# A change to a kernel

A Trainium2 kernel in raw Bass. Each change is traced through the code before it is run; then its result is given, and at the end why.

## The inputs

From the reference program:

~~~python
D_MODEL = 1024
BATCH = 1
SEQ = 256
DEPTH = 1
N_MEM = 256
SC_WIDTH = D_MODEL
SC_KERNEL = 3
CF_WIDTH = D_MODEL
CF_KERNEL = 31
XA_HEADS = 4
XA_HEAD_DIM = D_MODEL // XA_HEADS
PEER_HEADS = 8
PEER_NKEYS = 128
PEER_TOPK = 16
PEER_QDIM = 256
PEER_HALF = PEER_QDIM // 2
PEER_EXPERTS = PEER_NKEYS * PEER_NKEYS
PEER_CHUNK = 128
IN_COLS = 3 * SC_WIDTH + 2 * CF_WIDTH + 2 * D_MODEL
EPS = 1e-6
N_HEADS_A = 8
N_KV_A = 2
HEAD_DIM_A = 64
WINDOW = 128
BLOCK = 128
N_HEADS_B = 8
QK_NOPE = 64
QK_ROPE = 32
V_DIM_B = 64
Q_LORA = 256
KV_LORA = 128
ROPE_THETA = 10000.0
D_FF = 4 * D_MODEL
WIDTH_A = N_HEADS_A * HEAD_DIM_A
WIDTH_B = N_HEADS_B * V_DIM_B
KV_WIDTH_A = N_KV_A * HEAD_DIM_A
Q_HEAD_B = QK_NOPE + QK_ROPE
KV_HEAD_B = QK_NOPE + V_DIM_B
SPLITS = (D_MODEL, D_MODEL, WIDTH_A, KV_WIDTH_A, KV_WIDTH_A, Q_LORA, KV_LORA, QK_ROPE)
D_IN = int(sum(SPLITS))
SPLIT_IDX = tuple(int(i) for i in np.cumsum(SPLITS)[:-1])
_drawn_inputs = setup_inputs
def setup_inputs(seed=0):
    out = dict(first_inputs(seed))
    for name, value in second_inputs(seed + 1).items():
        if name != "x":
            out[name + "_2"] = value
    return out
def setup_inputs(seed=0):
    import zlib
    import numpy as np
    out = dict(_drawn_inputs(seed))
    spreads = {}
    factors = {'cf_b_pw1': 2.769,
     'cf_ln_g': 2.745,
     'cf_ln_b': 2.704,
     'norm_xa_g': 5.932,
     'norm_mem_g': 4.809,
     'q_a_norm_2': 7.439,
     'kv_a_norm_2': 4.657,
     'post_norm_mix_2': 3.743,
     'pre_norm_mlp_2': 12.825,
     'post_norm_mlp_2': 16.539,
     'sinks_2': 5.993}
    for name, (base, spread) in spreads.items():
        noise = np.random.default_rng([zlib.crc32(name.encode()), seed]).standard_normal(out[name].shape)
        drawn = base * np.exp(spread * noise) if base else spread * noise
        out[name] = __import__('jax').numpy.asarray(drawn.astype(out[name].dtype))
    for name, factor in factors.items():
        out[name] = (out[name] * factor).astype(out[name].dtype)
    return out
~~~

## The kernel

This version passes the check below. Parts that the changes do not touch are left out, as marked.

~~~python
from contextlib import ExitStack
import concourse.bass as bass
from concourse import mybir
F32, F32R, BF16 = mybir.dt.float32, mybir.dt.float32r, mybir.dt.bfloat16
I32, U32 = mybir.dt.int32, mybir.dt.uint32
ALU = mybir.AluOpType
ACT = mybir.ActivationFunctionType
AX = mybir.AxisListType.X
P = 128
SEQ = 256
D = 1024
DT = D // P
NC = SEQ // P
EPS = 1e-6
SCK, CFK = 3, 31
XH, XHD = 4, 256
PH, NKEYS, TOPK = 8, 128, 16
HA, HDA, KVA = 8, 64, 2
HB, NOPE, ROPE = 8, 64, 32
QHB, KVHB = NOPE + ROPE, 128
FF = 4096
RING, SLOT = 3, 2048
LEAD = 2
PAIRS = PH // 2
SEEN = 3 * P
ROWS_EARLY, ROWS_LATE = 5, 11
GROUP = 4
DIAGS = 8
# ... lines 29 to 53 left out
GATE_TILES = {16: (11, 12), 17: (13, 14), 18: (15,), **{i: (i - 5,) for i in range(5, 16)}}
def gate_tile(t):
    return ("ga", "gb")[t // DT], t % DT
def plan():
    p, split = [], {}
    def add(weight, blocks, name, per, engine, first=0):
        for n, b in enumerate(blocks):
            p.append((weight, b, [(name, first + n * per + j) for j in range(per)], engine))
    def other(name, n, engine, first=0):
        p.append((None, 0, [(name, first + i) for i in range(n)], engine))
# ... lines 64 to 79 left out
    add("w_xo", range(4), "xo", 2, "dve")
    for pair in range(PAIRS):
        add("w_peer_q", [2 * pair, 2 * pair + 1], "pq", 2, "act", 4 * pair)
        other("score", NC, "act", NC * pair)
        if pair == 0:
            other("htok", 4, "act")
    p.append(("w_in_2_tail", 0, [("ckv", 0), ("kr", 0)], "act"))
    add("w_in_2", [11], "cq", 2, "act")
    other("kv_square", 1, "act")
    p.append(("w_in_2", 10, [("ka", 0), ("va", 0), ("va", 1)], "act"))
    other("q_square", 1, "act")
    add("w_in_2", [8], "qa", 2, "act")
    split["vb", 3] = "w_kv_b_2", 0
    split["qb", HB - 1] = "w_q_b_2", 0
    for i in range(HA + HB + 3):
        if i >= 3:
            other(("apv", "bpv")[(i - 3) // HA], 1, "dve", (i - 3) % HA)
        if i == 0:
            add("w_in_2", [9], "qa", 2, "act", 2)
        elif i == 1:
            p.append(("w_kv_b_2", 0, [("kn", h) for h in range(HB)], "act"))
        elif i == 2:
            other("vb", 4, "act")
        elif i == 3:
            other("krot", 1, "dve")
            p.append(("w_q_b_2", 0, [("qb", h) for h in range(HB // 2)], "act"))
        elif i == 4:
            other("qb", HB // 2, "act", HB // 2)
        elif i in ROTATED:
            other("qrot", 2, "dve", ROTATED[i])
        for t in GATE_TILES.get(i, ()):
            if t % 2 == 0:
                split[gate_tile(t + 1)] = "w_in_2", t // 2
                p.append(("w_in_2", t // 2, [gate_tile(t)], "act"))
            else:
                p.append((None, 0, [gate_tile(t)], "act"))
    add("w_o_a_2", range(2), "oa", 4, "dve")
    add("w_o_b_2", range(2), "ob", 4, "dve")
# ... lines 118 to 122 left out
PLAN, SECOND_OF = plan()
LOADS = [(weight, b) for weight, b, _, _ in PLAN if weight]
LOAD_AT = {key: i for i, key in enumerate(LOADS)}
TILES = [(name, i, engine) for _, _, tiles, engine in PLAN for name, i in tiles]
TILE_AT = {(name, i): t for t, (name, i, _) in enumerate(TILES)}
LOAD_OF = {tile: LOAD_AT[weight, b] for weight, b, tiles, _ in PLAN if weight for tile in tiles}
LOAD_OF.update((tile, LOAD_AT[key]) for tile, key in SECOND_OF.items())
LAST_TILE = [max(TILE_AT[tile] for tile in LOAD_OF if LOAD_OF[tile] == i) for i in range(len(LOADS))]
FREE_ORDER = []
_seen = {"act": 0, "dve": 0}
for _, _, _e in TILES:
    _seen[_e] += 1
    FREE_ORDER.append((_e, _seen[_e]))
BEFORE_GATHERS = LOAD_OF["pq", 15]
DVE_BUSY = ([("w_in", b) for b in (*range(12), *range(20, 28))]
            + [("w_kv", b) for b in range(4, 8)] + [("cf_w_pw2", b) for b in range(2)]
# ... lines 139 to 147 stand in the diff
    WHOLE_USE[_i] = 1 + sum(WHOLE_SLOT[_j] == _at for _j in WHOLE[:_n])
    OCCUPANT[_at] = _i
def slots_of(i):
    first = (i - (BEFORE_GATHERS - RING + 1)) % RING
    return i % RING, RING + 2 * first, RING + 2 * first + 1
LO_BY, HI_COUNT, RAW_COUNT = [], [], []
_seen = {"dve": 0, "pool": 0}
for _i in range(len(LOADS)):
    HI_COUNT.append(_i + 1 - sum(_j <= _i for _j in WHOLE))
    RAW_COUNT.append(sum(_j % RING == _i % RING and _j not in WHOLE for _j in range(_i + 1)))
    if _i in WHOLE:
# ... lines 159 to 162 left out
    LO_BY.append((_e, _seen[_e]))
NORMS = [("mix", 8), ("mem", 8), ("ln_mean", 8), ("ln_var", 8), ("xa", 8), ("peer", 8), ("post_mix", 8), ("mlp", 8), ("post_mlp", 8)]
SQUARES = [(name, k) for name, k in NORMS if name != "ln_mean"]
ROOTS = [name for name, _ in NORMS if name != "ln_mean"]
NORM_AT = {name: i for i, (name, _) in enumerate(NORMS)}
NORMED = {}
_n = 0
for _name, _k in NORMS:
    if _name not in ("ln_mean", "xa", "mlp"):
        _n += _k
# ... lines 173 to 179 stand in the diff
_n = 0
for _name, (_k, _, _, _) in SPLITS.items():
    _n += _k
    SPLIT_ENDS[_name] = _n
SCALED = ("xa", "mlp")
def square_count(name, k):
    return sum(n for _, n in SQUARES[:ROOTS.index(name)]) + k + 1
def split_count(name, k):
    return SPLIT_ENDS[name] - SPLITS[name][0] + k + 1
UNITS = [("x", h) for h in range(XH)] + [("a", h) for h in range(HA)] + [("b", h) for h in range(HB)]
PV_TILES = {"a": "apv", "b": "bpv"}
U2 = NC * SEQ
def two_blocks(nc, T):
    ctx = ExitStack()
    with ctx:
# ... lines 195 to 198 left out
        W = DT * SEQ
        CFW, CXW = CFK - 1 + SEQ, SCK - 1 + SEQ
# ... lines 201 to 237 left out
        raw = sb("raw", RING * SLOT)
        w_hi = sb("w_hi", RING * SLOT, F32R)
        w_lo = sb("w_lo", RING * SLOT, F32R)
        x_hi_b, x_lo_b = sb("x_hi_b", W, F32R), sb("x_lo_b", W, F32R)
        (rows_early, scores, q_peer, cand, top_v, top_i, top_f, fin_v, fin_i, part_i, part_f, pick, expert, gates,
         gsum, stage, pre, gel, weight) = shared(
            ("rows_early", ROWS_EARLY * 2 * D, F32), ("scores", NC * PAIRS * 4 * NKEYS, F32), ("q_peer", 8 * SEQ, F32),
# ... lines 245 to 248 left out
        x_hi = [sb("x_hi_a", W, F32R), x_hi_b]
        x_lo = [sb("x_lo_a", W, F32R), x_lo_b]
# ... lines 251 to 258 left out
        square_gains, diag = h_norm[:, 0:D], h_norm[:, D:D + DIAGS * P]
# ... lines 260 to 268 left out
        def h_tile(k):
            return squares[:].rearrange("p (c t s) -> p t c s", c=NC, t=DT)[:, k]
        def by_chunk(tile):
            return tile.rearrange("p (c s) -> p c s", c=NC)
        late_places = list(range(RING))
        for load in range(BEFORE_GATHERS - RING + 1, BEFORE_GATHERS + 1):
            late_places += [RING + load % RING, 2 * RING + load % RING]
        late_places += [3 * RING, 3 * RING + 1]
        def expert_rows(k):
            if k < ROWS_EARLY:
                return rows_early[:, k * 2 * D:(k + 1) * 2 * D]
            at = late_places[k - ROWS_EARLY]
# ... lines 281 to 292 left out
        x_hi.append(hid_hi)
        x_lo.append(hid_lo)
# ... lines 295 to 304 left out
        def k_of(name, lo=0, hi=None):
            at = CONST_AT[name]
            n = dict(CONSTS)[name]
            return const[:, at + lo:at + (n if hi is None else hi)]
        ident = k_of("ident")
        def ct(buf, i, width=SEQ):
            return buf[:, i * width:(i + 1) * width]
        def acc(name, i, width=SEQ):
            return ACC[TILE_AT[name, i] % 4][:, 0:width]
        raw_landed = [sem(f"raw_landed{i}") for i in range(RING)]
        whole_landed = [sem(f"whole_landed{i}") for i in range(SLOTS)]
        w_hi_ready = sem("w_hi_ready")
        w_lo_ready = {"dve": sem("w_lo_by_dve"), "pool": sem("w_lo_by_pool")}
        x_hi_ready = sem("x_hi_ready")
        x_lo_ready = sem("x_lo_ready")
# ... lines 320 to 328 left out
        acc_ready = sem("acc_ready")
# ... lines 330 to 362 left out
        rows_free = sem("rows_free")
# ... lines 364 to 372 left out
        h_ready = sem("h_ready")
# ... lines 374 to 378 left out
        def done(ins, s, n=1):
            ins.then_inc(s, n)
            key = id(s)
            counts[key] = counts.get(key, 0) + n
            return s, counts[key]
        def wait_drained(eng, name, i):
            engine, n = FREE_ORDER[TILE_AT[name, i]]
            eng.wait_ge(acc_freed[engine], n)
        def wait_tile(eng, name, i):
            eng.wait_ge(acc_ready, TILE_AT[name, i] + 1)
        def ring(buf, i):
            words = T[LOADS[i][0]].shape[2]
            return buf[:, (i % RING) * SLOT:(i % RING) * SLOT + words]
        def wait_halves_free(eng, i):
# ... lines 393 to 399 stand in the diff
            api.tensor_tensor(ring(w_lo, i), ring(raw, i), ring(w_hi, i).bitcast(F32),
                              ALU.subtract).then_inc(w_lo_ready[LO_BY[i][0]], 1)
        def whole(i):
            at = late_places[WHOLE_SLOT[i]] * 2 * D
            return rows_late[:, at:at + T[LOADS[i][0]].shape[2]]
        block = ctx.enter_context(nc.Block())
        @block.sync
        def _(sp):
            sp.dma_start(x_res[:].rearrange("p (t s) -> p t s", t=DT),
                         T["x_t"].rearrange("(t p) s -> p t s", p=P)).then_inc(x_landed, 16)
            def load(i):
                name, b = LOADS[i]
                if i >= RING and i - RING not in WHOLE:
                    engine, n = LO_BY[i - RING]
                    sp.wait_ge(w_lo_ready[engine], n)
                elif i - RING in WHOLE:
                    sp.wait_ge(acc_ready, LAST_TILE[OCCUPANT[i % RING]] + 1)
                sp.dma_start(ring(raw, i), T[name][b]).then_inc(raw_landed[i % RING], 16)
# ... lines 418 to 427 stand in the diff
            load(1)
            sp.dma_start(const[:], T["consts"]).then_inc(const_landed, 16)
            sp.dma_start(mem_raw.rearrange("p (t s) -> p t s", t=DT),
                         T["mem_t"].rearrange("(t p) s -> p t s", p=P)).then_inc(mem_landed, 16)
            sp.dma_start(pos_i, T["positions_2"].to_broadcast([P, SEQ])).then_inc(pos_landed, 16)
            sp.dma_start(pos_ci[:], T["positions_col"]).then_inc(pos_landed, 16)
            sp.dma_start(subkeys[:].rearrange("p (a n) -> p a n", a=2), T["subkeys_t"].rearrange("a c n -> c a n")).then_inc(subkeys_landed, 16)
            for i in range(2, BEFORE_GATHERS + 1):
                load(i)
            for i in WHOLE:
                load_whole(i)
            for i in range(WHOLE.stop, len(LOADS)):
                load(i)
            for half in range(2):
                tiles = slice(half * DT // 2, (half + 1) * DT // 2)
                sp.wait_ge(residual_added, DT + tiles.stop)
                sp.dma_start(T["out_t"].rearrange("(t p) s -> p t s", p=P)[:, tiles],
                             x_res[:].rearrange("p (t s) -> p t s", t=DT)[:, tiles]).then_inc(out_stored, 16)
            sp.wait_ge(out_stored, 32)
        @block.gpsimd
        def _(pool):
# ... lines 449 to 458 left out
            def subtract_to(last):
                while n_lo[0] <= min(last, len(LOADS) - 1):
                    if n_lo[0] not in WHOLE and LO_BY[n_lo[0]][0] == "pool":
                        w_lo_split(pool, g, n_lo[0])
                    n_lo[0] += 1
            subtract_to(BEFORE_GATHERS)
            def gathers(head, stage_at, first=False):
                if not first:
                    g.tensor_copy(stage_at, expert[:, bass.ds(head * TOPK, TOPK)]).then_inc(staged, 1)
                    pool.wait_ge(staged, head)
                for k in range(TOPK):
                    if first:
                        if k == ROWS_EARLY:
                            for load in range(BEFORE_GATHERS - RING + 1, BEFORE_GATHERS + 1):
                                engine, n = LO_BY[load]
                                pool.wait_ge(w_lo_ready[engine], n)
                        elif k >= ROWS_EARLY + RING and (k - ROWS_EARLY - RING) % 2 == 0:
                            step = min((k - ROWS_EARLY - RING) // 2, RING - 1)
                            pool.wait_ge(acc_ready, LAST_TILE[BEFORE_GATHERS - RING + 1 + step] + 1)
                    else:
                        pool.wait_ge(rows_free, head * TOPK + (k + 1 - TOPK + DIAGS))
# ... lines 480 to 484 left out
            gathers(0, expert, first=True)
# ... lines 486 to 498 left out
            subtract_to(len(LOADS))
        @block.tensor
        def _(pe):
# ... lines 502 to 515 left out
            def whole_slot(name, b):
                i = LOAD_AT[name, b]
                pe.wait_ge(whole_landed[WHOLE_SLOT[i]], 16 * WHOLE_USE[i])
                return whole(i)
            def linear_whole(name, which, wname, b, cols, lo=0, rows=P):
                w = whole_slot(wname, b)
                for j, i in enumerate(which):
                    out = open_tile(name, i)
                    for k in range(DT):
                        at = k * cols + lo + j * P
                        pe.wait_ge(h_ready, DT + k + 1)
                        mm = nc.tensor.matmul(by_chunk(out[0:rows, 0:SEQ]), w[:, at:at + rows], h_tile(k),
                                              start=(k == 0), stop=(k == DT - 1))
                    mm.then_inc(acc_ready, 1)
            def halves(x, k, cols=slice(0, SEQ)):
                _, pair, first, _ = SPLITS[x]
                pe.wait_ge(x_lo_ready, split_count(x, k))
                return ct(x_hi[pair], first + k)[:, cols], ct(x_lo[pair], first + k)[:, cols]
            def three(out, stationary, moving, first, last):
                (s_hi, s_lo), (m_hi, m_lo) = stationary, moving
                nc.tensor.matmul(out, s_hi, m_hi, start=first, stop=False)
                nc.tensor.matmul(out, s_hi, m_lo, start=False, stop=False)
                return nc.tensor.matmul(out, s_lo, m_hi, start=False, stop=last)
            def linear(name, which, wname, b, x, kt, cols, lo=0, rows=P, first_k=0, after=None):
                w = slot(wname, b)
                for j, i in enumerate(which):
                    out = open_tile(name, i)
                    for k in range(kt):
                        at = k * cols + lo + j * P
                        mm = three(out[0:rows, 0:SEQ], [half[:, at:at + rows] for half in w],
                                   halves(x, first_k + k), k == 0, k == kt - 1)
                    mm.then_inc(acc_ready, 1)
                    if after is not None:
                        after(i)
            def layer(name, wname, x, after=None):
                for b in range(4):
                    linear(name, range(2 * b, 2 * b + 2), wname, b, x, DT, 256, after=after)
            def stat(name, ready, src=squares, ones=mean_d, only=None):
                n = NORM_AT[name]
                kt = NORMS[n][1]
                for k in range(kt) if only is None else only:
                    if k == 0 and n >= 1 and NORMS[n - 1][0] == "ln_mean":
                        pe.wait_ge(centred, DT)
                    elif k == 0 and n >= 1:
                        pe.wait_ge(rooted, ROOTS.index(NORMS[n - 1][0]) + 1)
                    ready(k)
                    mm = nc.tensor.matmul(STAT[:, 0:SEQ], ones[:], ct(src, k), start=(k == 0), stop=(k == kt - 1))
# ... lines 563 to 573 left out
            def attend_memory():
                for i in range(XH + 3):
# ... lines 576 to 593 left out
                    if i >= 3:
# ... lines 595 to 602 left out
                        mm.then_inc(acc_ready, 1)
# ... lines 604 to 624 left out
            def sum_values(u):
# ... lines 626 to 636 left out
                nc.tensor.matmul(out[r, P:SEQ], values[:, row + at:row + at + width], pt[:, SEQ:SEEN],
                                 start=False, stop=True).then_inc(acc_ready, 1)
# ... lines 639 to 645 left out
            for b in range(4):
                for name, first in (("c", 4), ("x", 8), ("b", 0)):
                    linear(name, range(2 * b, 2 * b + 2), "w_in", first + b, "h1", DT, 256)
            for name, first in (("gsc", 20), ("gcf", 24)):
                for b in range(4):
                    linear(name, range(2 * b, 2 * b + 2), "w_in", first + b, "h1", DT, 256)
            for b in range(4):
                w = slot("w_kv", 4 + b)
                for c in range(NC):
# ... lines 655 to 658 left out
                    mm.then_inc(acc_ready, 1)
            layer("k", "w_kv", "mem")
            stat("ln_mean", lambda k: pe.wait_ge(cf_ready, k + 1), cf_acc)
            for b in range(4):
                linear("sc", range(2 * b, 2 * b + 2), "sc_w_out", b, "sc", DT, 256)
# ... lines 664 to 671 left out
            layer("xo", "w_xo", "o", after=stat_after("peer"))
            for pair in range(PAIRS):
                for b in (2 * pair, 2 * pair + 1):
                    linear("pq", range(2 * b, 2 * b + 2), "w_peer_q", b, "peer", DT, 256)
                if pair == 0:
                    pe.wait_ge(subkeys_landed, 16)
                wait_drained(pe, "pq", 4 * pair + 3)
                for c in range(NC):
                    out = open_tile("score", NC * pair + c)
                    for j in range(4):
                        mm = nc.tensor.matmul(out[:, j * P:(j + 1) * P], ct(q_peer, (4 * pair + j) % 8)[:, c * P:(c + 1) * P],
                                              subkeys[:, (j % 2) * NKEYS:(j % 2 + 1) * NKEYS], start=True, stop=True)
                    mm.then_inc(acc_ready, 1)
                for n in range(4 if pair == 0 else 0):
# ... lines 686 to 690 left out
                    mm.then_inc(acc_ready, 1)
# ... lines 692 to 696 left out
            def add_rows(c, j, last=False):
                for k in range(TOPK):
                    pe.wait_ge(diag_ready, j * TOPK + (k + 1))
                    for t in range(DT):
                        mm = nc.tensor.matmul(ct(Y_ACC[c][t // 4], t % 4, P),
                                              expert_rows(k)[:, D + t * P:D + (t + 1) * P], ct(diag, k % DIAGS, P),
# ... lines 703 to 705 left out
                    mm.then_inc(y_ready if last and k == TOPK - 1 else rows_free, 1)
# ... lines 707 to 716 left out
            pe.sem_inc(rows_free, DIAGS)
            bracket(0, True)
            with pe.Fori(0, PH) as j:
# ... lines 720 to 722 left out
            add_rows(1, PH)
            add_rows(1, PH + 1)
            x_stats(0)
            with pe.Fori(PH + 2, 2 * PH - 1) as j:
                add_rows(1, j)
            add_rows(1, 2 * PH - 1, last=True)
# ... lines 729 to 731 left out
            def lora_stat(name, kt, ones, first):
                out = open_tile(name, 0)
                for k in range(kt):
                    pe.wait_ge(lora_squared, first + k + 1)
                    mm = nc.tensor.matmul(out[:, 0:SEQ], ones[:], ct(lora_squares, first + k),
                                          start=(k == 0), stop=(k == kt - 1))
                mm.then_inc(acc_ready, 1)
            def latent_keys():
                w = whole_slot("w_kv_b_2", 0)
                pe.wait_ge(lora_normed, 1)
                for h in range(HB):
                    out = open_tile("kn", h)
                    nc.tensor.matmul(out[0:NOPE, 0:SEQ], w[:, h * KVHB:h * KVHB + NOPE], c_kv[:],
                                     start=True, stop=True).then_inc(acc_ready, 1)
            def latent_values():
                w = whole_slot("w_kv_b_2", 0)
                for c in range(NC):
                    for part in range(2):
                        out = open_tile("vb", 2 * c + part)
                        nc.tensor.matmul(out[:, :], c_kv[:, c * P:(c + 1) * P], w[:, part * 512:(part + 1) * 512],
                                         start=True, stop=True).then_inc(acc_ready, 1)
            def latent_queries(heads):
                w = whole_slot("w_q_b_2", 0)
                for h in heads:
                    out = open_tile("qb", h)
# ... lines 757 to 761 left out
                    mm.then_inc(acc_ready, 1)
            def beside_attention(i):
                if i == 0:
                    linear_whole("qa", range(2, 4), "w_in_2", 9, 256)
                elif i == 1:
                    latent_keys()
                elif i == 2:
                    latent_values()
                elif i == 3:
                    wait_drained(pe, "kr", 0)
                    out = open_tile("krot", 0)
                    nc.tensor.matmul(out[0:QHB, 0:SEQ], rot, k_r[NOPE:QHB, :], start=True, stop=True).then_inc(acc_ready, 1)
                    latent_queries(range(HB // 2))
                elif i == 4:
                    latent_queries(range(HB // 2, HB))
                elif i in ROTATED:
                    for h in (ROTATED[i], ROTATED[i] + 1):
                        out = open_tile("qrot", h)
                        wait_drained(pe, "qb", h)
                        nc.tensor.matmul(out[0:QHB, 0:SEQ], rot, ct(q_b, h)[NOPE:QHB, :],
# ... lines 782 to 788 stand in the diff
            lora_stat("kv_square", 1, mean_kv, 0)
            linear_whole("ka", range(1), "w_in_2", 10, 256)
            w = whole_slot("w_in_2", 10)
            for c in range(NC):
                out = open_tile("va", c)
                for k in range(DT):
                    mm = nc.tensor.matmul(out[:, 0:P], h_piece(c, k), w[:, k * 256 + P:(k + 1) * 256],
                                          start=(k == 0), stop=(k == DT - 1))
                mm.then_inc(acc_ready, 1)
            lora_stat("q_square", 2, mean_q, 1)
            linear_whole("qa", range(2), "w_in_2", 8, 256)
            for i in range(HA + HB + 3):
                u = XH + i
                if i < HA + HB:
                    if i == 0:
                        wait_drained(pe, "qa", 0)
                    elif i == 2:
                        wait_drained(pe, "qa", 1)
                    elif i == 4:
                        wait_drained(pe, "qa", 3)
                    elif i >= HA:
# ... lines 810 to 818 left out
            for name, wname in (("oa", "w_o_a_2"), ("ob", "w_o_b_2")):
                for b in range(2):
                    linear(name, range(4 * b, 4 * b + 4), wname, b, name, 4, 512)
            layer("wo", "w_out_2", "wo", after=stat_after("post_mix"))
            for half in range(2):
                for b in range(8):
                    if (half, b) == (0, 1):
                        stat_sq("mlp")
                    linear("up", range(FH * half + 2 * b, FH * half + 2 * b + 2), "w_up_2", 8 * half + b, "mlp", DT, 256)
                for b in range(8):
                    linear("down", [8 * half + b], "w_down_2", 2 * b + half, f"hid{half}", FH, P,
                           after=None if half == 0 else lambda i: stat_after("post_mlp")(i - 8))
            assert tile[0] == len(TILES)
        @block.scalar
        def _(act):
            s = nc.scalar
            def square(name, ready, src):
                for k in range(dict(NORMS)[name]):
                    square_tile(name, k, ready, src)
            def square_tile(name, k, ready, src):
                if k == 0 and ROOTS.index(name):
# ... lines 840 to 851 stand in the diff
            n_hi = [0]
            def ahead(name, i):
                if (name, i) in LOAD_OF:
                    at = LOAD_OF[name, i]
                    if at not in WHOLE:
                        round_to(min(at + LEAD, BEFORE_GATHERS) if at <= BEFORE_GATHERS else at + LEAD)
            def round_to(last):
                while n_hi[0] <= min(last, len(LOADS) - 1):
                    i = n_hi[0]
                    n_hi[0] += 1
                    if i in WHOLE:
                        continue
                    act.wait_ge(raw_landed[i % RING], 16 * RAW_COUNT[i])
                    wait_halves_free(act, i)
                    s.activation(ring(w_hi, i), ring(raw, i), ACT.Copy).then_inc(w_hi_ready, 1)
            def normed_tile(norm_name):
                first = NORMED[norm_name] - dict(NORMS)[norm_name]
                return lambda k: act.wait_ge(normed, first + k + 1)
# ... lines 870 to 880 left out
            def drain(name, i, out, func=ACT.Copy, width=SEQ, bias=None, rows=slice(0, P)):
                ahead(name, i)
# ... lines 883 to 885 left out
            def softmax_memory():
                for i in range(XH + 1):
                    if i < XH:
# ... lines 889 to 891 left out
                        for c in range(NC):
                            at = NC * (i % 2) + c
                            s.activation(ct(probs, at), ct(SCORE[i % 2], c), ACT.Exp, bias=neg_max[:, at:at + 1],
                                         scale=XHD ** -0.5, accum_out=row_sum[:, at:at + 1]).then_inc(s_exp, 1)
                    if i >= 1:
# ... lines 897 to 900 left out
                        s.activation(ct(probs_t, u % 2, U2), TRANS[u % 2][:, :], ACT.Copy).then_inc(pt_copied, 1)
# ... lines 902 to 912 left out
            def normalise(u):
                act.wait_ge(inverse_ready, u - XH + 1)
                for c in range(NC):
                    at = NC * (u % 2) + c
                    p_c = seen(probs, u)[:, SEEN_BY[c]]
                    ins = s.activation(p_c, p_c, ACT.Copy, scale=row_inv[:, at:at + 1])
                ins.then_inc(p_ready, 1)
            def copy_transposed(u):
# ... lines 921 to 924 left out
                s.activation(seen(seen_t, u), TRANS[u % 2][:, 0:SEEN], ACT.Copy).then_inc(pt_copied, 1)
# ... lines 926 to 928 left out
            round_to(0)
            root("mix")
            split_all("h1", normed_tile("mix"), h_norm)
            round_to(1)
            for b in range(4):
                for i in range(2 * b, 2 * b + 2):
                    drain("g", i, ct(sig, i), ACT.Sigmoid, bias=v("cf_b_pw1", 8 + i))
                ahead("a", 2 * b)
# ... lines 937 to 939 left out
                elif b == 1:
                    root("mem")
                elif b == 2:
# ... lines 943 to 946 left out
            for b in range(4):
                for i in range(2 * b, 2 * b + 2):
                    drain("c", i, ct(c_buf, i))
                ahead("x", 2 * b)
                ahead("b", 2 * b)
# ... lines 952 to 955 left out
            for b in range(4):
                for c in range(NC):
                    i = NC * b + c
                    drain("v", i, v_mem[:, c * D + b * 256:c * D + (b + 1) * 256], width=256)
                    split_hi("sc", i, drained_tile("b"), ct(c_buf, i))
# ... lines 961 to 964 left out
            for b in range(2):
                ahead("sc", 2 * b)
            root("ln_var")
            for i in range(8):
                normed_tile("ln_var")(i)
                s.activation(ct(cf_acc, i), ct(sig, i), ACT.Sigmoid, bias=v("cf_ln_b", i)).then_inc(ln_sig, 1)
                if i % 2:
                    split_hi("pw", i - 1, lambda k: act.wait_ge(ln_out, k + 1), ct(sig, i - 1))
                    split_hi("pw", i, lambda k: act.wait_ge(ln_out, k + 1), ct(sig, i))
                if i == 3:
                    ahead("sc", 4)
            ahead("sc", 6)
            for i in range(8):
                ahead("pw", i)
                split_hi("merge", i, lambda k: act.wait_ge(merged, k + 1), ct(gate_sc, i))
            for i in range(8):
                ahead("mix", i)
                square_tile("xa", i, drained_tile("mix"), x_res)
                split_hi("xa", i, lambda k: None, ct(x_res, i), scale=v("norm_xa_g", i))
            root("xa")
            for i in range(8):
                ahead("q", i)
            softmax_memory()
            split_all("o", drained_tile("xpv", lambda k: k // 2), o_x)
            for i in range(8):
                ahead("xo", i)
                square_tile("peer", i, drained_tile("xo"), x_res)
            root("peer")
            split_all("peer", normed_tile("peer"), h_norm)
# ... lines 994 to 997 left out
            for pair in range(PAIRS):
                for i in range(4 * pair, 4 * pair + 4):
                    drain("pq", i, ct(q_peer, i % 8))
                for c in range(NC):
                    drain("score", NC * pair + c, ct(scores, c * PAIRS + pair, 512), width=512)
                for i in range(4 if pair == 0 else 0):
                    drain("htok", i, h_tok[:, i * 512:(i + 1) * 512], width=512)
                if pair == PAIRS - 2:
                    exp_gates(0)
            def head(g_, side, groups=None):
                for q, (lo, hi) in enumerate(groups or [(at, at + GROUP) for at in range(0, TOPK, GROUP)]):
                    act.wait_ge(dotted, g_ * TOPK + hi)
                    s.activation(gel[:, lo:hi], pre[:, side * TOPK + lo:side * TOPK + hi], ACT.Gelu).then_inc(gelu_done, 1)
                    act.wait_ge(weight_ready, g_ * (TOPK // GROUP) + (q + 1))
                    for k in range(lo, hi):
                        act.wait_ge(rows_free, g_ * TOPK + (k + 1))
                        s.activation(ct(diag, k % DIAGS, P), ident, ACT.Copy,
                                     scale=weight[:, side * TOPK + k:side * TOPK + k + 1]).then_inc(diag_ready, 1)
# ... lines 1016 to 1032 left out
            head(PH, 0)
            exp_gates(PAIRS + 1)
            square_x(0)
            head(PH + 1, 1)
# ... lines 1037 to 1042 left out
            head(NC * PH - 2, 0)
            head(NC * PH - 1, 1, LAST_GROUPS)
# ... lines 1045 to 1048 left out
            def square_lora(name, n, first, latent):
                wait_drained(act, name, n)
                s.activation(ct(lora_squares, first + n), ct(latent, n), ACT.Square).then_inc(lora_squared, 1)
# ... lines 1052 to 1057 left out
            s.activation(k_r[NOPE:QHB, :], acc("kr", 0)[0:ROPE, :], ACT.Copy).then_inc(acc_freed["act"], 1)
# ... lines 1059 to 1063 left out
            for kv in range(KVA):
                for half in range(2):
                    ins = s.activation(ct(k_a, kv)[half * HDA:(half + 1) * HDA, :],
                                       acc("ka", 0)[kv * HDA:(kv + 1) * HDA, :], ACT.Copy)
# ... lines 1068 to 1075 left out
            def beside_attention(i):
# ... lines 1077 to 1079 left out
                elif i == 1:
                    for h in range(HB):
                        wait_tile(act, "kn", h)
                        s.activation(ct(k_b, h)[0:NOPE, :], acc("kn", h)[0:NOPE, :], ACT.Copy).then_inc(acc_freed["act"], 1)
                elif i == 2:
# ... lines 1085 to 1087 left out
                elif i in (3, 4):
                    for h in range(HB // 2 * (i - 3), HB // 2 * (i - 2)):
                        wait_tile(act, "qb", h)
                        s.activation(ct(q_b, h)[0:QHB, :], acc("qb", h)[0:QHB, :], ACT.Copy).then_inc(acc_freed["act"], 1)
                    if i == 4:
                        wait_drained(act, "krot", 0)
                        for h in range(HB):
                            s.activation(ct(k_b, h)[NOPE:QHB, :], k_r[NOPE:QHB, :], ACT.Copy).then_inc(rope_ready, 1)
                for t in GATE_TILES.get(i, ()):
                    name, n = gate_tile(t)
# ... lines 1098 to 1105 stand in the diff
                u = XH + i
                if i < HA + HB:
                    exponents(u)
                if 1 <= i <= HA + HB:
                    normalise(u - 1)
                if 2 <= i < HA + HB + 2:
                    copy_transposed(u - 2)
                beside_attention(i)
            split_all("ob", drained_tile("bpv", lambda k: 2 * k + 1), o_b)
            for name, gate in (("ga", gate_a), ("gb", gate_b)):
                wait_drained(act, name, DT - 1)
                for half in range(2):
                    at = ct(gate, half, 4 * SEQ)
                    s.activation(at, at, ACT.Sigmoid).then_inc(gates_open, 1)
                    ahead("oa", 4)
            for i in range(8):
                ahead("oa", i)
            for i in range(8):
                ahead("ob", i)
                split_hi("wo", i, lambda k: act.wait_ge(merged, DT + k + 1), ct(gate_a, i))
# ... lines 1126 to 1129 left out
            for i in range(DT):
                split_hi("mlp", i, lambda k: act.wait_ge(residual_added, k + 1), ct(x_res, i),
                         scale=v("pre_norm_mlp_2", i))
                square_tile("mlp", i, lambda k: None, x_res)
            root("mlp")
            for half in range(2):
                for i in range(FH):
                    ahead("up", FH * half + i)
                    split_hi(f"hid{half}", i, lambda k: act.wait_ge(hid_ready, FH * half + k + 1), ct(hid, i % 4))
                for i in range(8):
                    if half == 0:
                        drain("down", i, ct(h_norm, i))
                    else:
                        ahead("down", 8 + i)
# ... lines 1144 to 1146 left out
        def _(dve):
# ... lines 1148 to 1153 left out
            def norm(name, src, gain, dst, by=None):
                rstd_of(name, by)
                for i in range(NORMS[NORM_AT[name]][1]):
                    tok = done(w_.scalar_tensor_tensor(out=ct(dst, i), in0=ct(src, i), scalar=v(gain, i),
# ... lines 1158 to 1160 left out
            def split_lo(x, k, src, gain=None):
                _, pair, first, reader = SPLITS[x]
                if reader is not None and k == 0:
                    dve.wait_ge(acc_ready, TILE_AT[reader] + 1)
                dve.wait_ge(x_hi_ready, split_count(x, k))
                out, hi = ct(x_lo[pair], first + k), ct(x_hi[pair], first + k).bitcast(F32)
                if gain is None:
                    ins = w_.tensor_tensor(out, src, hi, ALU.subtract)
                else:
                    ins = w_.scalar_tensor_tensor(out=out, in0=src, scalar=v(gain, k), in1=hi,
                                                  op0=ALU.mult, op1=ALU.subtract)
                ins.then_inc(x_lo_ready, 1)
            def split_all(x, src):
                for k in range(SPLITS[x][0]):
                    split_lo(x, k, ct(src, k))
            def norm_split(name, src, gain, dst, x):
                rstd_of(name)
                k = NORMS[NORM_AT[name]][1]
                for i in range(k + 1):
                    if i < k:
                        done(w_.scalar_tensor_tensor(out=ct(dst, i), in0=ct(src, i), scalar=v(gain, i),
# ... lines 1182 to 1185 left out
            def ahead(name, i):
                if (name, i) in LOAD_OF:
                    at = LOAD_OF[name, i]
                    if at not in WHOLE:
                        subtract_to(min(at + LEAD, BEFORE_GATHERS) if at <= BEFORE_GATHERS else at + LEAD)
            def subtract_to(last):
                while n_lo[0] <= min(last, len(LOADS) - 1):
                    if n_lo[0] not in WHOLE and LO_BY[n_lo[0]][0] == "dve":
                        w_lo_split(dve, w_, n_lo[0])
                    n_lo[0] += 1
# ... lines 1196 to 1198 left out
            subtract_to(0)
            norm_split("mix", x_res, "norm_mix_g", h_norm, "h1")
            subtract_to(1)
            def rope_angles():
                link(w_.tensor_copy(pos_row[:], pos_i))
                link(w_.tensor_copy(pos_col[:], pos_ci[:]))
                for c in range(NC):
                    keys = (c + 1) * P
                    d = dist[:, SEEN_BY[c]]
                    link(w_.tensor_scalar(d, pos_row[:, 0:keys], pos_col[:, c:c + 1], None, ALU.subtract))
# ... lines 1209 to 1214 left out
                link(w_.tensor_scalar(turns[r, :], turns[r, :], ROUND, None, ALU.subtract))
# ... lines 1216 to 1224 left out
            for i in range(8):
                ahead("a", i)
# ... lines 1227 to 1233 left out
                elif i == 5:
                    split_all("mem", mem_raw)
                elif i == 6:
# ... lines 1237 to 1241 left out
            def conformer_taps():
                for pair in range(4):
                    last = {}
                    for k in range(CFK):
                        for i in (2 * pair, 2 * pair + 1):
                            src = ct(cf_in, i, CFW)[:, k:k + SEQ]
# ... lines 1248 to 1361 left out
            def front(u):
# ... lines 1363 to 1368 left out
                if kind == "a":
                    dve.wait_ge(alibi_ready, u - XH + 1)
                    scale, bias = HDA ** -0.5, seen(alibi, u)
                else:
                    scale, bias = QHB ** -0.5, k_of("causal")
# ... lines 1374 to 1429 left out
            def choose(p):
# ... lines 1431 to 1434 left out
                for first in (0, 2):
                    top16([(ct(cand, j, NKEYS), top_work[j % 2][:, 0:NKEYS], ct(top_v, j, TOPK), ct(top_i, j, TOPK))
                           for j in (first, first + 1)], step)
# ... lines 1438 to 1462 left out
                w_.tensor_tensor(gp, fv, fv[:, :, 0:1].to_broadcast([P, 2, TOPK]), ALU.subtract).then_inc(gates_in, 1)
# ... lines 1464 to 1478 left out
            for i in range(0, 8, 2):
                ahead("pq", i)
# ... lines 1481 to 1483 left out
            for i in range(8, 16, 2):
                ahead("pq", i)
            wait_drained(dve, "htok", 3)
            def products(g_, c, side, pieces=(), last=False):
                pieces = iter(pieces)
                def weigh(q, lo, hi):
                    dve.wait_ge(gelu_done, g_ * (TOPK // GROUP) + (q + 1))
                    w_.tensor_tensor(weight[:, side * TOPK + lo:side * TOPK + hi], gel[:, lo:hi],
                                     gates[:, bass.ds(g_ * TOPK + lo, hi - lo)], ALU.mult).then_inc(weight_ready, 1)
                for k in range(TOPK):
# ... lines 1494 to 1498 left out
                    if last:
                        for q, (lo, hi) in enumerate(LAST_GROUPS):
                            if k == hi - 1:
                                weigh(q, lo, hi)
# ... lines 1503 to 1525 left out
            def h_of(c, k):
                w_.scalar_tensor_tensor(out=h_piece(c, k), in0=x_piece(c, k), scalar=gain_h[:, k:k + 1],
                                        in1=rstd[:, 0:P], op0=ALU.mult, op1=ALU.mult).then_inc(h_ready, 1)
# ... lines 1529 to 1533 left out
            def norm_first_chunk():
# ... lines 1535 to 1538 left out
                dve.wait_ge(h_ready, DT)
                scale_residual(0, rstd)
            def pair(p, c):
                products(p * 2, c, 0, choose_next(p))
                products(p * 2 + 1, c, 1)
            pair(0, 0)
            with dve.Fori(1, PAIRS) as p:
                pair(p, 0)
            spread_gains()
            products(PH, 1, 0, choose_next(PAIRS))
            take_y(0)
            products(PH + 1, 1, 1)
            pair(PAIRS + 1, 1)
            norm_first_chunk()
            with dve.Fori(PAIRS + 2, NC * PAIRS - 1) as p:
                pair(p, 1)
            products(NC * PH - 2, 1, 0, finish(NC * PAIRS - 1))
            products(NC * PH - 1, 1, 1, last=True)
# ... lines 1557 to 1563 left out
                wait_tile(dve, name, i)
                link(w_.tensor_tensor(turns[r, :], acc(name, i)[r, :], sin_t[r, :], ALU.mult))
                link(w_.tensor_tensor(raw_rows, raw_rows, cos_t[r, :], ALU.mult))
                dve.wait_ge(*freed(w_.tensor_tensor(raw_rows, raw_rows, turns[r, :], ALU.add)))
            def norm_lora(name, kt, gain, latent):
                wait_drained(dve, name, 0)
                link(w_.reciprocal(rstd[:], root_buf[:]))
                for n in range(kt):
                    done(w_.scalar_tensor_tensor(out=ct(latent, n), in0=ct(latent, n), scalar=v(gain, n), in1=rstd[:],
                                                 op0=ALU.mult, op1=ALU.mult), lora_normed)
# ... lines 1574 to 1585 stand in the diff
                elif i == 15:
# ... lines 1587 to 1594 stand in the diff
                u = XH + i
                if i < HA + HB:
                    front(u)
                if 1 <= i <= HA + HB:
                    inverse_sums(u - 1)
                if i >= 3:
                    take_values(u - 3)
                beside_attention(i)
            wait_drained(dve, "bpv", HB - 1)
            split_all("ob", o_b)
            for i in range(8):
                ahead("oa", i)
                wait_tile(dve, "oa", i)
                dve.wait_ge(gates_open, 1 + i // 4)
                freed(w_.tensor_tensor(ct(gate_a, i), acc("oa", i), ct(gate_a, i), ALU.mult))
            wait_drained(dve, "oa", 7)
            for i in range(8):
                ahead("ob", i)
                wait_tile(dve, "ob", i)
                dve.wait_ge(gates_open, 3 + i // 4)
                dve.wait_ge(*freed(w_.tensor_tensor(ct(gate_b, i), acc("ob", i), ct(gate_b, i), ALU.mult)))
# ... lines 1616 to 1619 left out
            for i in range(0, 8, 2):
                ahead("wo", i)
# ... lines 1622 to 1638 left out
            for half in range(2):
                x = f"hid{half}"
                for i in range(FH):
                    ahead("up", FH * half + i)
# ... lines 1643 to 1645 left out
                    if i >= 4:
                        dve.wait_ge(x_lo_ready, split_count(x, i - 4))
                    elif half:
                        dve.wait_ge(x_lo_ready, split_count("hid0", FH - 1))
# ... lines 1650 to 1655 left out
                for i in range(8):
                    ahead("down", 8 * half + i)
# ... lines 1658 to 1686 left out
def kernel(**inputs):
# ... lines 1688 to 1701 left out
    for name, n in VECS:
# ... lines 1703 to 1705 left out
        elif name.endswith("conv_w"):
# ... lines 1707 to 1715 left out
    whole = one["w_in_2"].shape[1] // 256 * 256
    arrays["w_in_2"] = host_tiles(one["w_in_2"][:, :whole], 256)
    arrays["w_in_2_tail"] = host_tiles(one["w_in_2"][:, whole:], one["w_in_2"].shape[1] - whole)
# ... lines 1719 to 1725 left out
~~~

## The check

Each version is built for the chip and then run in the instruction-level simulator with its race detector on. The run must end, and the outputs must be finite and agree with the reference within bounds. A version can fail by a data race, a semaphore race, a deadlock, NaN or inf, wrong values, a read of memory that it has not written, or a refusal by the build. The simulator fills memory that was never written with NaN and refuses most reads of bytes that still belong to an earlier tile.

## Change 1, to the kernel above

~~~diff
--- before.py
+++ after.py
@@ -139,9 +139,9 @@
             + [("w_peer_q", b) for b in range(2, 6)]
             )
 BY_DVE = range(LOAD_OF["pq", 12], LOAD_OF["gb", 7])
-WHOLE = range(BEFORE_GATHERS + 1, LOAD_OF["gb", 7] + 1)
+WHOLE = range(BEFORE_GATHERS + 1, LOAD_OF["ga", 0])
 SLOTS = 9
-WHOLE_SLOT = dict(zip(WHOLE, [*range(SLOTS), 0, 1, 2, 7, 8, 6]))
+WHOLE_SLOT = dict(zip(WHOLE, (0, 1, 2, 3, 4, 7, 8)))
 OCCUPANT, WHOLE_USE = {}, {}
 for _n, _i in enumerate(WHOLE):
     _at = WHOLE_SLOT[_i]
@@ -173,7 +173,7 @@
         NORMED[_name] = _n
 SPLITS = {"h1": (8, 0, 0, None), "mem": (8, 1, 0, None), "sc": (8, 0, 0, ("gcf", 7)), "pw": (8, 1, 0, ("k", 7)),
           "merge": (8, 0, 0, ("sc", 7)), "xa": (8, 1, 0, ("pw", 7)), "o": (8, 0, 0, ("mix", 7)),
-          "peer": (8, 1, 0, ("q", 7)), "oa": (4, 1, 0, ("qb", 7)), "ob": (4, 1, 4, ("qb", 7)),
+          "peer": (8, 1, 0, ("q", 7)), "h2": (8, 0, 0, ("xo", 7)), "oa": (4, 1, 0, ("qb", 7)), "ob": (4, 1, 4, ("qb", 7)),
           "wo": (8, 0, 0, ("gb", 7)), "mlp": (8, 1, 0, ("ob", 7)), "hid0": (FH, 2, 0, None),
           "hid1": (FH, 2, 0, ("down", 7))}
 SPLIT_ENDS = {}
@@ -393,7 +393,7 @@
             if i >= RING and i - RING not in WHOLE:
                 eng.wait_ge(acc_ready, LAST_TILE[i - RING] + 1)
             elif i - RING in WHOLE:
-                eng.wait_ge(acc_ready, max(LAST_TILE[OCCUPANT[at]] for at in slots_of(i)[1:]) + 1)
+                eng.wait_ge(acc_ready, max([LAST_TILE[OCCUPANT[at]] for at in slots_of(i)[1:] if at in OCCUPANT], default=0) + 1)
         def w_lo_split(eng, api, i):
             eng.wait_ge(w_hi_ready, HI_COUNT[i])
             wait_halves_free(eng, i)
@@ -418,10 +418,7 @@
             def load_whole(i):
                 name, b = LOADS[i]
                 n, at = i - WHOLE[0], WHOLE_SLOT[i]
-                if n < SLOTS:
-                    sp.wait_ge(rows_free, NC * PH * TOPK - TOPK + DIAGS + ROWS_EARLY + max(n + 1, RING))
-                else:
-                    sp.wait_ge(acc_ready, LAST_TILE[WHOLE[at]] + 1)
+                sp.wait_ge(rows_free, NC * PH * TOPK - TOPK + DIAGS + ROWS_EARLY + max(at + 1, RING))
                 sp.dma_start(whole(i), T[name][b]).then_inc(whole_landed[at], 16)
             sp.dma_start(vec[:], T["vecs"]).then_inc(vec_landed, 16)
             load(0)
@@ -782,7 +779,7 @@
                                          start=True, stop=True).then_inc(acc_ready, 1)
                 for t in GATE_TILES.get(i, ()):
                     name, n = gate_tile(t)
-                    linear_whole(name, [n], "w_in_2", t // 2, 256, lo=(t % 2) * P)
+                    linear(name, [n], "w_in_2", t // 2, "h2", DT, 256, lo=(t % 2) * P)
             linear_whole("ckv", range(1), "w_in_2_tail", 0, P + ROPE)
             linear_whole("kr", range(1), "w_in_2_tail", 0, P + ROPE, lo=P, rows=ROPE)
             linear_whole("cq", range(2), "w_in_2", 11, 256)
@@ -840,12 +837,12 @@
                     act.wait_ge(stat_ready, NORM_AT[ROOTS[ROOTS.index(name) - 1]] + 1)
                 ready(k)
                 s.activation(ct(squares, k), ct(src, k), ACT.Square).then_inc(squared, 1)
-            def split_hi(x, k, ready, src, **scale):
+            def split_hi(x, k, ready, src, view=lambda tile: tile, **scale):
                 _, pair, first, reader = SPLITS[x]
                 if reader is not None and k == 0:
                     act.wait_ge(acc_ready, TILE_AT[reader] + 1)
                 ready(k)
-                s.activation(ct(x_hi[pair], first + k), src, ACT.Copy, **scale).then_inc(x_hi_ready, 1)
+                s.activation(view(ct(x_hi[pair], first + k)), src, ACT.Copy, **scale).then_inc(x_hi_ready, 1)
             def split_all(x, ready, src, at=0):
                 for k in range(SPLITS[x][0]):
                     split_hi(x, k, ready, ct(src, at + k))
@@ -1098,8 +1095,11 @@
                     drain(name, n, ct((gate_a, gate_b)[t // DT], n))
                 if i == 13:
                     split_all("oa", drained_tile("apv", lambda k: 2 * k + 1), o_a)
-                if i == 15:
-                    round_to(LOAD_OF["oa", 0])
+                if 1 <= i <= 4:
+                    for k in (2 * i - 2, 2 * i - 1):
+                        split_hi("h2", k, lambda k: act.wait_ge(h_ready, DT + k + 1), h_tile(k), by_chunk)
+                if i == 3:
+                    round_to(LOAD_OF["ga", 0])
                 elif i == 18:
                     ahead("oa", 0)
             for i in range(HA + HB + 3):
@@ -1574,12 +1574,22 @@
             norm_lora("kv_square", 1, "kv_a_norm_2", c_kv)
             norm_lora("q_square", 2, "q_a_norm_2", c_q)
             def beside_attention(i):
+                if 1 <= i <= 4:
+                    for k in (2 * i - 2, 2 * i - 1):
+                        dve.wait_ge(x_hi_ready, split_count("h2", k))
+                        w_.tensor_tensor(by_chunk(ct(x_lo[0], k)), h_tile(k), by_chunk(ct(x_hi[0], k).bitcast(F32)),
+                                         ALU.subtract).then_inc(x_lo_ready, 1)
                 if i == 3:
                     dve.wait_ge(rope_ready, 2)
                     rotate("krot", 0, k_r[r, :])
                 elif i in ROTATED:
                     for h in (ROTATED[i], ROTATED[i] + 1):
                         rotate("qrot", h, ct(q_b, h)[r, :])
+                if i == 4:
+                    subtract_to(LOAD_OF["ga", 0])
+                for t in GATE_TILES.get(i, ()):
+                    if t % 2 == 0 and t < 14:
+                        ahead(*gate_tile(t))
                 if i == 13:
                     wait_drained(dve, "apv", HA - 1)
                     split_all("oa", o_a)
@@ -1587,8 +1597,6 @@
                     dve.wait_ge(x_rooted, 4)
                     link(w_.reciprocal(pos_row[:, P:2 * P], pos_row[:, P:2 * P]))
                     dve.wait_ge(*scale_residual(1, pos_row))
-                elif i == 16:
-                    subtract_to(LOAD_OF["oa", 0])
                 elif i == 18:
                     ahead("oa", 0)
             for i in range(HA + HB + 3):
~~~

### Trace

1. The hunks in order.
 - WHOLE shrinks to the loads before `("ga", 0)`. WHOLE_SLOT becomes (0,1,2,3,4,7,8).
 - SPLITS gains "h2" on pair 0 (`x_hi_a`, `x_lo_a`), with reader ("xo", 7).
 - `wait_halves_free` skips slots that have no occupant.
 - `load_whole` always waits on `rows_free`, keyed by `at`.
 - PE gate tiles change from `linear_whole` to `linear` over ring halves and "h2".
 - `split_hi` gains `view`.
 - ACT `beside_attention` writes "h2" hi halves at i = 1..4 after its drains, and rounds the first gate load at i = 3.
 - DVE `beside_attention` writes "h2" lo halves at i = 1..4 before its rotations, and subtracts gate weights from i = 4.
 - The DVE branch for i = 16 is dropped.

2. Slot count. Let B = BEFORE_GATHERS. The loads after B are: tail B+1, cq B+2, ka/va B+3, qa B+4, qa B+5 (i=0), w_kv_b_2 B+6 (i=1), w_q_b_2 B+7 (i=3), then ga 0 at B+8. WHOLE is therefore B+1..B+7, seven loads for seven listed slots. Each slot is used once, so every WHOLE_USE is 1 and `whole_landed` needs 16.

3. `load_whole` thresholds. The wait value is 256 − 16 + 8 + 5 + max(at+1, 3). For at = 8 that is 262. Row k = 13 of the last `add_rows` brings `rows_free` to 8 + 240 + 14 = 262. The final total is 8 + 255 = 263, because the last row goes to `y_ready`. The wait is reachable and exact. For at = 0 it asks for 256, later than necessary and harmless.

4. Ring reuse by B+8..B+10. `slots_of(B+8)` gives first = (10) % 3 = 1, so halves slots 5 and 6, which no whole load occupies. The new default makes the wait `acc_ready >= 1`, which orders nothing by itself. Are the old expert rows there still being read? ACT first waits `raw_landed`. That DMA waits `LAST_TILE[OCCUPANT[i % RING]] + 1`, a tile of B+1..B+3, and PE issues those after every `add_rows`. The Trainium skill's TensorE page states that matmuls start and complete in program order, so the row reads are over. B+9 maps to slots 7 and 8 (last tile qb 7). B+10 maps to 3 and 4 (last tile qa 3). This closes.

5. The "h2" counters. In SPLITS, "h2" stands after "peer" and before "oa", and ACT issues it in that order (i = 1..4, with "oa" at i = 13). Pair 0 was last read for "o" by the xo tiles, and "wo" takes pair 0 only after ("gb", 7). Shapes: `h_tile(k)` is [128, 2, 128], and `by_chunk(ct(...))` is [128, 2, 128]. `h_ready` reaches DT + 8, as the existing waits in `linear_whole` need. No fault in the data itself.

6. Order across engines at i = 1. PE issues kn 0..7. ACT drains them all and then does `split_hi("h2", 0)` and `split_hi("h2", 1)`. DVE waits `x_hi_ready` for k = 0, 1. The kn tiles are drained by "act", and DVE owes nothing to them. The wait ends. At i = 2, vb 0..3 are likewise drained by ACT alone.

7. Order across engines at i = 3. Does any ACT drain before the "h2" write depend on a DVE action after the "h2" wait? The plan adds for i = 3: `other(("apv", "bpv")...)` (apv 0, dve), `other("krot", 1, "dve")`, then `("w_q_b_2", 0, [("qb", h) for h in range(HB // 2)], "act")`. Numbering from T: apv 0 = T, krot = T+1, qb 0 = T+2, qb 1 = T+3, qb 2 = T+4, qb 3 = T+5. `acc` uses `ACC[TILE_AT[name, i] % 4]`, so qb 2 takes apv 0's accumulator and qb 3 takes krot's.

8. The waits around those tiles.
 - DVE runs `take_values(u - 3)` before `beside_attention(i)`, so apv 0 is drained and qb 2 can open.
 - DVE then enters `beside_attention(3)`. Its first block is `dve.wait_ge(x_hi_ready, split_count("h2", k))` for k = 4, 5. Only after that come `dve.wait_ge(rope_ready, 2)` and `rotate("krot", 0, k_r[r, :])`, whose last instruction frees krot through `freed(...)`.
 - ACT in `beside_attention(3)` first runs `for h in range(HB // 2 * (i - 3), HB // 2 * (i - 2))`, that is qb 0..3, each with `wait_tile(act, "qb", h)`. The "h2" block for k = 4, 5 stands below that loop.
 - PE does krot, then `latent_queries(range(HB // 2))`, with `open_tile("qb", h)` for each head.

9. Following the chain. DVE waits for hi half k = 4 of "h2". ACT will write it only after qb 3 is ready. PE cannot open qb 3 until krot's accumulator is drained. krot is drained only by DVE's rotation, which stands behind the wait on "h2" k = 4. The body of `open_tile` is left out, but four accumulators, `acc_freed` and FREE_ORDER exist to hold a tile until the one four earlier is drained.
 Can another increment satisfy `x_hi_ready`? By i = 2, ACT has made the count for "h2" k = 0..3. The next increment is k = 4 itself, because "oa" comes at i = 13. Can DVE pass over its wait? The queue is in order, and the Trainium skill's PSUM page calls VectorE's queue strict FIFO. The cycle stays closed on every schedule.

10. In the version before the change, DVE at i = 3 went straight to `rope_ready` and the rotation. krot was then freed without anything from ACT's qb loop, so the accumulator sequence is sound there. The new DVE block in front of the rotation makes the cycle.

11. Remaining places. At i = 4 the tiles are apv 1, qb 4..7. qb 7 reuses apv 1's bank, which `take_values` drains before `beside_attention`, so no second cycle arises there. ACT rounds B+8 at i = 3 and DVE subtracts it at i = 4, which is consistent. DVE's `ahead` for t = 12 at i = 16 reaches B+16, whose halves wait for tile 11, issued by PE in that same step and drained by ACT. The engine choice for B+15 is in lines left out, but either engine's subtraction loop reaches it.

12. Weighing. Slots, thresholds, counters and shapes hold. The one fault is the circular wait at i = 3 among DVE (`x_hi_ready`), ACT (`acc_ready` for qb 3) and PE (krot's accumulator). It does not depend on timing and comes before any gate tile is computed. The forecast is a hang with all three engines waiting.

Verdict before the run: it deadlocks (chance of passing: 4 in 100).

### Result

The version deadlocked.

~~~text
DeadlockException: Deadlock detected!
simulate(): machine quiescent with 14 timeline(s) still parked — deadlock:
  Core 0: DVE waits for ACT, ACT waits for PE, PE waits for DVE.
  The program has branches, so an instruction said to be still to come may never run.
  Core 0: DVE is stuck at I-14551 (TensorTensor, kernel.py:1580): x_hi_ready (Sem115) is 68 and must be >= 69. ACT I-11328 (Activation, kernel.py:845) would add 1, but comes 1 instruction after I-11326, where ACT is stuck; 59 more instructions would add to it.
  Core 0: ACT is
~~~

## Trying a fix

Steps 7 to 9 already found this. DVE at line 1580 lacks `x_hi_ready` 69: eight earlier splits give 64, "h2" tiles 0 to 3 give 68. Tile 4 follows qb 3, which needs krot's bank, freed by DVE. The message is cut at ACT's wait. Rotation must precede the "h2" wait.

~~~diff
--- before.py
+++ after.py
@@ -1575,9 +1575,4 @@
             norm_lora("q_square", 2, "q_a_norm_2", c_q)
             def beside_attention(i):
-                if 1 <= i <= 4:
-                    for k in (2 * i - 2, 2 * i - 1):
-                        dve.wait_ge(x_hi_ready, split_count("h2", k))
-                        w_.tensor_tensor(by_chunk(ct(x_lo[0], k)), h_tile(k), by_chunk(ct(x_hi[0], k).bitcast(F32)),
-                                         ALU.subtract).then_inc(x_lo_ready, 1)
                 if i == 3:
                     dve.wait_ge(rope_ready, 2)
@@ -1586,4 +1581,9 @@
                     for h in (ROTATED[i], ROTATED[i] + 1):
                         rotate("qrot", h, ct(q_b, h)[r, :])
+                if 1 <= i <= 4:
+                    for k in (2 * i - 2, 2 * i - 1):
+                        dve.wait_ge(x_hi_ready, split_count("h2", k))
+                        w_.tensor_tensor(by_chunk(ct(x_lo[0], k)), h_tile(k), by_chunk(ct(x_hi[0], k).bitcast(F32)),
+                                         ALU.subtract).then_inc(x_lo_ready, 1)
                 if i == 4:
                     subtract_to(LOAD_OF["ga", 0])
~~~

With `rotate("krot", ...)` first, krot is freed, PE opens qb 3, ACT drains it and writes "h2" tile 4, and DVE's wait ends. The order of `x_lo_ready` increments stays "h2" before "oa", and no memory is added. Steps 1, 2 and 4 need no krot rotation from DVE behind the wait. The remaining risk is a fault in the later gate loads, or another use of `x_hi_a` or `x_lo_a` in a left-out line; neither is visible in the printed code. Chance of passing: 84 in 100.

The patched version passed the check.

The pass confirms that the circular wait at i = 3 is gone and that the later gate loads hold in the simulator; the patched version was not run on a chip. The patch cures the fault and keeps every part of the change. It gives up only the place of DVE's "h2" subtractions at i = 3 ahead of the krot rotation. That qb 3 waits for krot's drain rests on the left-out body of `open_tile`.

## Why change 1 failed

The deciding rule is that an in-order engine must not wait for another engine's instruction in front of the drain which that instruction, or one ahead of it in that engine's queue, needs. It comes from the code's waits, plus the PSUM page of the Trainium skill, which calls the ScalarE and VectorE queues strict FIFO. Before the change nothing from ACT's qb loop stood in front of the rotation. By this rule the chip's engines would wait for ever too.

The trace in hindsight. The trace's forecast was right, and steps 7 to 9 decided it. The recount agrees elsewhere: 262 and 263 for `rows_free`, and halves slots 5 and 6, 7 and 8, 3 and 4 for B+8 to B+10.

Step 9 rested on the left-out body of `open_tile`; "PE waits for DVE" and the pass of the patched version support that reading. Step 11 left the engine of B+15 to left-out lines; the failing run stopped before it, and the patched version keeps those lines and passed. The slot, threshold and shape findings of steps 2 to 5 are consistent with that pass.

To carry over. When a change adds a cross-engine wait in front of an instruction that drains a rotating accumulator, trace what the awaited engine must finish first. Check whether any of that work needs, or stands behind, the next tile in the same accumulator, which here comes four places later.
